# A change to a kernel

A Trainium2 kernel in raw Bass. Each change is traced through the code before it is run; then its result is given, and at the end why.

## The inputs

From the reference program:

~~~python
D_MODEL = 1024
BATCH = 1
SEQ = 256
DEPTH = 1
GRID_W = 64
Q_BLOCK = 128
ROPE_THETA = 10000.0
EPS = 1e-6
H_A = 8
QK_NOPE = 64
QK_ROPE = 32
V_DIM_A = 64
Q_LORA = 256
KV_LORA = 128
H_B = 8
KV_B = 2
HD_B = 64
D_FF = 4 * D_MODEL
PLE_DIM = 256
IN_SPLITS = [Q_LORA, KV_LORA + QK_ROPE, H_B * HD_B, KV_B * HD_B, KV_B * HD_B, D_MODEL, D_MODEL]
D_IN = sum(IN_SPLITS)
DEPTH_2 = 2
BLOCK_Q = 128
D_FF_2 = 2816
GLA_HEADS = 4
GLA_DK = 64
GLA_DV = 128
GLA_GATE_RANK = 16
GLA_GATE_NORMALIZER = 16.0
GLA_CHUNK = 64
FOX_HEADS = 8
FOX_DH = 64
DSA_HEADS = 16
DSA_DH = 64
DSA_LATENT = 256
IDX_HEADS = 8
IDX_DIM = 64
TOPK_MAX = 256
T5_BUCKETS = 32
T5_MAX_DIST = 128
N_EVEN = (DEPTH_2 + 1) // 2
N_ODD = DEPTH_2 // 2
EVEN_SIZES = (GLA_HEADS * GLA_DK, GLA_HEADS * GLA_DK, GLA_HEADS * GLA_DV, GLA_HEADS * GLA_DV, GLA_GATE_RANK,
              FOX_HEADS * FOX_DH, FOX_HEADS * FOX_DH, FOX_HEADS * FOX_DH, FOX_HEADS)
D_IN_EVEN = sum(EVEN_SIZES)
D_IN_ODD = sum(ODD_SIZES)
def setup_inputs(seed=0):
    out = dict(first_inputs(seed))
    for name, value in second_inputs(seed + 1).items():
        if name != "x":
            out[name + "_2"] = value
    return out
def setup_inputs(seed=0):
    import zlib
    import numpy as np
    out = dict(_drawn_inputs(seed))
    spreads = {}
    factors = {'g_mix': 3.051,
     'g_qa': 4.685,
     'g_kva': 3.415,
     'g_qn': 5.531,
     'g_kn': 4.638,
     'g_ple': 3.424,
     'gla_b_gate_2': 4.844,
     'gla_norm_g_2': 3.801,
     'mla_kv_norm_g_2': 7.814,
     'final_norm_g_2': 2.722}
    for name, (base, spread) in spreads.items():
        noise = np.random.default_rng([zlib.crc32(name.encode()), seed]).standard_normal(out[name].shape)
        drawn = base * np.exp(spread * noise) if base else spread * noise
        out[name] = __import__('jax').numpy.asarray(drawn.astype(out[name].dtype))
    for name, factor in factors.items():
        out[name] = (out[name] * factor).astype(out[name].dtype)
    return out
~~~

## The kernel

This version passes the check below. Parts that the changes do not touch are left out, as marked.

~~~python
from contextlib import ExitStack
import concourse.bass as bass
from concourse import mybir
import numpy as np
F = mybir.dt.float32
R = mybir.dt.float32r
ACT = mybir.ActivationFunctionType
ALU = mybir.AluOpType
AX = mybir.AxisListType
# ... lines 10 to 16 stand in the diff
GONE = -3e38
H2 = 2816
def plan():
    out = []
    def cols(tag, w, k, c0, n, kts=None):
        out.append((tag, [(w, 128 * t, c0, n) for t in (kts or range(k))]))
    def wide(tag, w, c0):
        for part in range(2):
            cols(f"{tag}.{part}", w, 8, c0, 512, range(4 * part, 4 * part + 4))
    def halves(*tags):
# ... lines 27 to 52 stand in the diff
    cols("pg0.1", "w_ple_gate", 0, 0, 512, range(4, 8))
# ... lines 54 to 60 stand in the diff
    for g in range(2):
        cols(f"go{g}", "even_in", 8, 1024 + 256 * g, 256)
    cols("qg", "even_in", 8, 0, 256)
    cols("kg", "even_in", 8, 256, 256)
    for n, c0 in (("qf", 1552), ("kf", 2064)):
# ... lines 66 to 82 left out
CONST = dict(ident=(0, 128), tri=(128, 128), ones=(256, 128), tri64=(384, 128), m64=(512, 128), cm=(640, 256),
             cosA=(896, 64), sinA=(960, 64), cosB=(1024, 128), sinB=(1152, 128), hot=(1280, 512), sel=(1792, 1024),
             mhalf=(2816, 16))
NCONST = 2832
GAIN = dict(g_mix=(0, 8), g_qa=(8, 2), g_kva=(10, 1), g_mlp=(11, 8), g_ple=(19, 8), n00=(27, 8), n01=(35, 8),
            n02=(43, 8), n10=(51, 8), n11=(59, 8), n12=(67, 8), g_gla=(75, 1), g_ckv=(76, 2))
NGAIN = 78
# ... lines 90 to 107 left out
        co, si = np.cos(a), np.sin(a)
# ... lines 109 to 129 left out
class Lane:
    def __init__(self, sem):
        self.sem, self.n, self.q, self.seen = sem, 0, [], {}
    def add(self, fn, after, mark=True):
        waits = []
# ... lines 135 to 142 left out
        self.q.append((waits, fn, self.sem if mark else None, 1))
        if mark:
            self.n += 1
            return (self.sem, self.n)
        return None
    def dma(self, out, in_, sem, value, after):
        self.add(lambda e: e.dma_start(out, in_), after, mark=False)
        waits, fn, _, _ = self.q.pop()
        self.q.append((waits, fn, sem, 16))
        return (sem, value)
    def play(self, eng):
        for waits, fn, sem, by in self.q:
# ... lines 155 to 157 left out
            if sem is not None:
                ins.then_inc(sem, by)
def program(nc, W, XIN, PT_IN, CST, GNS, GQK, GFIN, GFIN2, GLAG, FOXB, T5, OUT):
    P = plan()
    with ExitStack() as ctx:
        def sb(name, shape, dt=F):
            return ctx.enter_context(nc.sbuf_tensor(name, shape, dt))
        def sem(name):
            return ctx.enter_context(nc.semaphore(name))
        ps = [ctx.enter_context(nc.psum_tensor(f"ps{i}", [128, 512], F)) for i in range(8)]
        raw = sb("raw", [128, NRAW, CW])
        whi = sb("whi", [128, NHL, CW], R)
        wlo = sb("wlo", [128, NHL, CW], R)
        X = sb("X", [128, 2, D])
        xn = sb("xn", [128, 2, D])
        xnf = xn[:, :, :].rearrange("p t d -> p (t d)")
        hh = sb("hh", [128, 8, S], R)
        hl = sb("hl", [128, 8, S], R)
        cst = sb("cst", [128, NCONST])
        gns = sb("gns", [128, NGAIN])
        pbuf = sb("pbuf", [128, 3, 512])
        ptb = sb("ptb", [128, 2, 512])
        ra = sb("ra", [128, 4096], R)
# ... lines 181 to 186 stand in the diff
        scratch = nc.dram_tensor("t5_rows", [16, 512], F, kind="Internal")
# ... lines 188 to 193 stand in the diff
        s_bias = [sem(f"s_bias{i}") for i in range(3)]
        s_gf = sem("s_gf")
        s_out = sem("s_out")
        def C(name, rows=128):
            o, n = CONST[name]
            return cst[0:rows, o:o + n]
        def G(name):
            o, n = GAIN[name]
            return gns[:, o:o + n]
        def far(o, n):
            return fa[:, o:o + n]
        def rar(o, n):
            return ra[:, o:o + n]
        def vcopy(o, i, *w):
            return VE.add(lambda e: e.tensor_copy(o, i), w)
        def vtt(o, a, b, op, *w):
            return VE.add(lambda e: e.tensor_tensor(o, a, b, op), w)
        def vts(o, a, s1, s2, op0, op1, *w):
            if s2 is None:
                return VE.add(lambda e: e.tensor_scalar(o, a, s1, None, op0), w)
            return VE.add(lambda e: e.tensor_scalar(o, a, s1, s2, op0, op1), w)
        def vstt(o, a, s, b, op0, op1, *w):
            return VE.add(lambda e: e.scalar_tensor_tensor(out=o, in0=a, scalar=s, in1=b, op0=op0, op1=op1), w)
        def vred(o, a, op, *w, negate=False):
            return VE.add(lambda e: e.tensor_reduce(o, a, AX.X, op, negate=negate), w)
        def vrecip(o, a, *w):
            return VE.add(lambda e: e.reciprocal(o, a), w)
        def vset(o, v, *w):
            return VE.add(lambda e: e.memset(o, v), w)
        def act(o, i, f, *w, scale=1.0, bias=None, accum=None):
            if bias is None and accum is None:
                return AC.add(lambda e: e.activation(o, i, f, scale=scale), w)
            if accum is None:
                return AC.add(lambda e: e.activation(o, i, f, bias=bias, scale=scale), w)
            if bias is None:
                return AC.add(lambda e: e.activation(o, i, f, scale=scale, accum_out=accum), w)
            return AC.add(lambda e: e.activation(o, i, f, bias=bias, scale=scale, accum_out=accum), w)
        def ppow(o, a, n, *w):
            ex = C("mhalf")[:, 0:1].to_broadcast([128, n])
            return PO.add(lambda e: e.tensor_tensor(o, a, ex, ALU.pow), w)
        def mm(o, l, r, first, last, *w, mark=False):
            return PE.add(lambda e: e.matmul(o, l, r, start=first, stop=last, skip_group_check=True), w, mark)
        def tp(o, i, *w, mark=False):
            n = i.shape[0]
            ident = C("ident")[0:n, 0:n]
            return PE.add(lambda e: e.transpose(o, i, ident), w, mark)
        free = {b: [] for b in range(8)}
        def all_now():
            return [(l.sem, l.n) for l in (PE, AC, VE, PO) if l.n]
        loaded, ready, used = {}, {}, {}
        width = [sum(n for *_, n in pieces) for _, pieces in P]
        def load(i):
            if i < len(P):
                k = i % NRAW
                loaded[i] = SP.dma(raw[:, k, 0:width[i]], W[i, :, 0:width[i]], s_raw[k], 16 * (i // NRAW + 1),
                                   [ready.get(i - NRAW)])
# ... lines 250 to 256 left out
        def take(tag):
            i = at[0]
            assert P[i][0] == tag, (P[i][0], tag)
            at[0] += 1
            return i
        held = []
        def done(i, tok, hold=False):
            used[i] = tok
            if hold:
                held.append(i + NHL)
            else:
                split(i + NHL)
        def release():
            while held:
                split(held.pop(0))
        def mm3(o, lh, ll, rh, rl, first, last, *w, mark=False):
            mm(o, lh, rh, first, False, *w)
            mm(o, lh, rl, False, False)
            return mm(o, ll, rh, False, last, mark=mark)
        def gemm_b(tag, xh, xl, nk, wd, outs, *w, hold=False):
            i = take(tag)
            s = i % NHL
            w = (ready[i],) + w
            for f, o in enumerate(outs):
                for k in range(nk):
                    c = k * wd + f * 128
                    t = mm3(o, whi[:, s, c:c + 128], wlo[:, s, c:c + 128], xh[:, k, :], xl[:, k, :],
                            k == 0, k == nk - 1, *w, mark=(f == len(outs) - 1 and k == nk - 1))
# ... lines 285 to 291 stand in the diff
            for n, k in enumerate(ks):
                for t in range(2):
                    tk = slice(128 * t, 128 * t + 128)
                    for c, o in enumerate(outs[t]):
                        a = n * wd + c * 512
                        b = min(a + 512, (n + 1) * wd)
                        tok = mm3(o, xh[:, k, tk], xl[:, k, tk], whi[:, s, a:b], wlo[:, s, a:b],
# ... lines 299 to 305 stand in the diff
            gemm_a(tag + ".0", xh, xl, range(4), 512, outs, True, False, *w, [free[b] for b in banks])
            return gemm_a(tag + ".1", xh, xl, range(4, 8), 512, outs, False, True)
        def norm_stat(src, d, junk, o, *w):
# ... lines 309 to 332 left out
        ACC = [[0, 1], [2, 3]]
        accs = [[ps[b][:, :] for b in r] for r in ACC]
        joins = [0]
# ... lines 336 to 345 left out
        def square_half(q, c, rt):
            out = []
            for t in range(2):
                sl = slice(c * 512, (c + 1) * 512)
                junk[t, c] = act(xn[:, t, sl], X[:, t, sl], ACT.Square, rt[t], junk.get((t, c)),
                                 accum=st[:, q + 2 * c + t:q + 2 * c + t + 1])
                out.append(junk[t, c])
            return out
        def turn_half(c, gain, rt, src=X):
# ... lines 355 to 369 left out
        def rms_inv(o, q, *w):
            m = vtt(st[:, q + 4:q + 6], st[:, q:q + 2], st[:, q + 2:q + 4], ALU.add, *w)
            m = vts(st[:, q + 4:q + 6], st[:, q + 4:q + 6], 1.0 / D, EPS, ALU.mult, ALU.add, m)
            return ppow(o, st[:, q + 4:q + 6], 2, m)
        def diagonal(r, tok):
            return [vts(rbb[:, 1, 128 * t:128 * t + 128], C("ident"), r[:, t:t + 1], None, ALU.mult, None, tok, rbd[0])
                    for t in range(2)]
        rbd = [None]
        def spread(dg, b):
            now = all_now()
            for t in range(2):
                y = mm(ps[b][:, 128 * t:128 * t + 128], C("ones"), rbb[:, 1, 128 * t:128 * t + 128], True, True, dg,
                       free[b], mark=(t == 1))
            rbd[0] = y
            y = act(rbb[:, 0, :], ps[b][:, 0:256], ACT.Copy, y, now)
            free[b] = [y]
            return y
        def join(c0, c1, scale, gain):
# ... lines 388 to 399 left out
            def second():
                n1 = turn_half(1, gain, rt1)
                dg = diagonal(r, rtok)
# ... lines 403 to 414 stand in the diff
                    if not i1:
                        i1.append(take(f"{tag}1.1"))
# ... lines 417 to 440 left out
        def opening(tags, banks, J):
# ... lines 442 to 448 left out
            if late is not None:
                n1, dg = J["second"]()
                late()
            ta = b_part(ii[0], range(4, 8), o[0], False, True, n1)
            done(ii[0], ta)
            rbt = spread(dg, 0)
# ... lines 455 to 471 stand in the diff
                    s1[h] = mm(o, hd["q"](t), hd["k"](kl[t]), True, more is None, *w, free[b],
                               mark=(t == 1 and more is None))
                    if more is not None:
# ... lines 475 to 481 stand in the diff
                    e = hd["ev"](ps[b], src, s1[h], ex.get(h - 2))
                    free[b] = [e]
                else:
                    src = ps[b][:, 0:tot]
# ... lines 486 to 512 left out
            def weigh(h):
# ... lines 514 to 522 left out
                if par:
# ... lines 524 to 526 left out
                    outs.append(t)
            for i in range(n + 3):
# ... lines 529 to 551 stand in the diff
        kaT = far(5952, 2048).rearrange("p (h c) -> p h c", h=8)
        va = far(8000, 1024).rearrange("p (t h c) -> p t h c", t=2, h=8)
        qbT = far(9024, 1024).rearrange("p (h c) -> p h c", h=4)
        kbT = far(10048, 512).rearrange("p (h c) -> p h c", h=2)
        kp = far(10560, 192).rearrange("p (t c) -> p t c", t=2)
        gqk = far(10816, 640)
        cqh = rar(0, 512).rearrange("p (k c) -> p k c", k=2)
        cql = rar(512, 512).rearrange("p (k c) -> p k c", k=2)
# ... lines 560 to 578 stand in the diff
        SCA = float(np.float32(96 ** -0.5))
        for t in range(2):
# ... lines 581 to 597 left out
        for t in range(2):
            for c in range(2):
# ... lines 600 to 603 left out
                y = vcopy(va[:, t, 4 * c:4 * c + 4, :],
                          ps[b][:, :].rearrange("p (h c) -> p h c", h=4)[:, :, 64:128], t0)
# ... lines 606 to 630 stand in the diff
            cb = C("cosA")[:, 32 * t:32 * t + 32].unsqueeze(1).to_broadcast([128, 8, 32])
            sb0 = C("sinA")[:, 32 * t:32 * t + 16].unsqueeze(1).to_broadcast([128, 8, 16])
            sb1 = C("sinA")[:, 32 * t + 16:32 * t + 32].unsqueeze(1).to_broadcast([128, 8, 16])
            a = vtt(t1, qv, cb, ALU.mult, qt, wx)
            b = vtt(t2[:, :, 0:16], qv[:, :, 16:32], sb0, ALU.mult)
# ... lines 636 to 642 stand in the diff
        free[0] = [y]
        att = [y]
        for h in range(8):
            b = (4, 5, 6, 7)[h // 2]
            for t in range(2):
                c = 256 * (h % 2) + 128 * t
                t0 = tp(ps[b][0:96, c:c + 128], qa[:, t, 96 * h:96 * h + 96], kt, free[b], mark=(h % 2 == 1 and t == 1))
            if h % 2:
# ... lines 651 to 688 stand in the diff
                for t in range(2):
# ... lines 690 to 700 left out
        free[3] = [y]
        att.append(y)
        def head_a(h):
            return dict(q=lambda t: qaT[0:96, h, 128 * t:128 * t + 128], k=lambda n: kaT[0:96, h, 0:n],
                        v=lambda k: va[:, k, h, :])
        def head_b(h):
            lo = 64 * (h % 2)
            g = h // 4
            return dict(q=lambda t: qbT[lo:lo + 64, h // 2, 128 * t:128 * t + 128],
                        k=lambda n: kbT[lo:lo + 64, g, 0:n],
# ... lines 711 to 765 stand in the diff
            ut[g] = vtt(ul[:, s3, :], fu[:, s, :], uh[:, s3, :].bitcast(F), ALU.subtract, a)
        def down(i, g, cs, first, last):
# ... lines 768 to 770 left out
            for k in range(2):
                for t in range(2):
                    tk = slice(128 * t, 128 * t + 128)
                    for c in cs:
                        a = k * 1024 + c * 512
                        tok = mm3(accs[t][c], u2[0][:, k, tk], u2[1][:, k, tk], whi[:, s, a:a + 512],
                                  wlo[:, s, a:a + 512], first and k == 0, last and k == 1, *w,
                                  mark=(k == 1 and t == 1 and c == cs[-1]))
# ... lines 779 to 794 stand in the diff
                    ii[g] = take(f"{tag}{g}")
                    tok = down(ii[g], g, (0,), False, g == n - 1)
                return tok
            def c1(g):
# ... lines 799 to 810 left out
        def mlp(J):
# ... lines 812 to 819 left out
            def up(g):
                b = 4 + g % 4
# ... lines 822 to 828 stand in the diff
        gf = far(4096, 1024)
        gfd = PO.dma(gf, GFIN.partition_broadcast(128), s_gf, 16, now)
        ph = rar(3072, 512).rearrange("p (k c) -> p k c", k=2)
        pl = rar(3584, 512).rearrange("p (k c) -> p k c", k=2)
        c0, c1 = mlp(J)
        a = act(ph, pf, ACT.Copy, pd)
        pt0 = vtt(pl, pf, ph.bitcast(F), ALU.subtract, a)
        J = join(c0, c1, 1.0, G("g_ple"))
        now = all_now()
        gs = far(0, 2048).rearrange("p (t d) -> p t d", t=2)
# ... lines 839 to 846 left out
        n1, _ = J["second"]()
        pg(1, 0)
        t0 = gemm_a("ple", ph, pl, range(2), 1024, accs, True, True, pt0, [free[b] for b in range(4)])
        tg = [pg(0, 1, n1)]
        Y = far(5120, 2048).rearrange("p (t d) -> p t d", t=2)
# ... lines 852 to 874 left out
        tok = pg(1, 1)
        n0 = turn_half(0, G("n00"), yt0, Y)
        sq = ple_squares(0, xt0, yt0)
# ... lines 878 to 896 left out
        J = dict(n0=n0, second=second, r=r12, rtok=m, late=late)
        def swiglu(layer, half, J):
# ... lines 899 to 918 left out
            def up(g):
                bk = 4 + 2 * (g % 2)
                o = [[ps[bk + j][:, 0:256], ps[bk + j][:, 256:512]] for j in range(2)]
                ya = end_a(g, gemm_b(f"{a}{g}", hh, hl, 8, 256, o[0], free[bk], hold=True))
# ... lines 923 to 929 stand in the diff
            for f in c1:
                tok = f()
# ... lines 932 to 935 left out
        nm = norm_t(lambda t: X[:, t, :], D, G("n01"), hh, hl, xr, (PE.sem, PE.n), banks=(4, 5, 6, 7))
        now = all_now()
# ... lines 938 to 957 left out
        mh = rar(0, 2048).rearrange("p (k c) -> p k c", k=8)
        ml = rar(2048, 2048).rearrange("p (k c) -> p k c", k=8)
        t0 = gemm_a("small", hh, hl, range(8), 24, [[ps[0][:, 0:24]], [ps[1][:, 0:24]]], True, True, nm, free[0], free[1])
# ... lines 961 to 969 left out
        free[2] = [g1]
# ... lines 971 to 978 left out
        fx = [vtt(sm_[:, t, 16:24], sm_[:, t, 16:24], fb8[:, :], ALU.add, sy, IN) for t in range(2)]
        lg = log_sigmoid(gk.rearrange("p t c -> p (t c)"), ps[3][:, :], ga, ge, t0)
        free[3] = [lg]
# ... lines 982 to 984 left out
        t0 = wide_a("vg", hh, hl, (4, 5))
# ... lines 986 to 1000 left out
        free[2] = [y]
# ... lines 1002 to 1007 left out
        t0 = gemm_b("qg", hh, hl, 8, 256, [ps[0][:, 0:256], ps[0][:, 256:512]], free[0])
        yq = vstt(qd.rearrange("p r c -> p (r c)"), ps[0][:, :], 0.125, eG.rearrange("p r c -> p (r c)"),
                  ALU.mult, ALU.mult, t0, e1)
        free[0] = [yq]
        t0 = gemm_b("kg", hh, hl, 8, 256, [ps[1][:, 0:256], ps[1][:, 256:512]], free[1])
        yk = vtt(kdc.rearrange("p r c -> p (r c)"), ps[1][:, :], enG.rearrange("p r c -> p (r c)"), ALU.mult, t0, e2)
        ye = vtt(ke.rearrange("p r c -> p (r c)"), ps[1][:, :], eE.rearrange("p r c -> p (r c)"), ALU.mult, e3)
        free[1] = [ye]
        mm(ps[3][0:8, 0:256], lf[:, 0, :], cst[:, CONST["tri"][0]:CONST["tri"][0] + 256], True, False, lff, free[3])
        t0 = mm(ps[3][0:8, 128:256], lf[:, 1, :], C("tri"), False, True, mark=True)
        yf = vts(nFT, ps[3][0:8, 0:256], -1.0, None, ALU.mult, None, t0)
        free[3] = [yf]
        mm(ps[3][:, 0:8], C("tri"), lf[:, 0, :], True, True, free[3])
        mm(ps[3][:, 8:16], C("ones"), lf[:, 0, :], True, False)
        t0 = mm(ps[3][:, 8:16], C("tri"), lf[:, 1, :], False, True, mark=True)
        yF = vcopy(Ft, ps[3][:, 0:16].rearrange("p (t c) -> p t c", t=2), t0)
        free[3] = [yF]
# ... lines 1025 to 1044 left out
        free[6] = [y]
# ... lines 1046 to 1087 left out
        now = all_now()
# ... lines 1089 to 1092 left out
        for n, (nme, dst, sc) in enumerate((("qf", qf, 0.125), ("kf", kf, 1.0))):
# ... lines 1094 to 1100 left out
        t0 = wide_a("vf", hh, hl, (4, 5))
# ... lines 1102 to 1116 left out
        c0, c1 = proj_halves("eo", mh, ml, gm, at2)
        J = join(c0, c1, 1.0, G("n02"))
        c0, c1 = swiglu(0, 1, J)
        J = join(c0, c1, 0.5, G("n10"))
        c0, c1 = swiglu(1, 0, J)
        xr = plain_join(c0, c1, 0.5)
        nm = norm_t(lambda t: X[:, t, :], D, G("n11"), hh, hl, xr, (PE.sem, PE.n), banks=(4, 5, 6, 7))
        now = all_now()
# ... lines 1125 to 1139 left out
        t0 = mm(ps[0][0:16, :], t5s[:, :], C("hot", 32), True, True, IN, free[0], mark=True)
        y = vcopy(fa[0:16, 10592:11104], ps[0][0:16, :], t0, now)
        free[0] = [y]
        t5w = PO.dma(scratch.ap(), fa[0:16, 10592:11104], s_t5w, 16, [y])
        t0 = gemm_a("ckv", hh, hl, range(8), 256, [[ps[1][:, 0:256]], [ps[2][:, 0:256]]], True, True, nm, free[1], free[2])
# ... lines 1145 to 1149 left out
        t0 = gemm_a("kwi", hh, hl, range(8), 72, [[ps[3][:, 0:72]], [ps[0][:, 0:72]]], True, True, free[3], free[0])
# ... lines 1151 to 1167 left out
        free[3] = [y]
# ... lines 1169 to 1228 left out
        t0 = gemm_a("uv", ch, cl, range(2), 1024, accs, True, True, [free[b] for b in range(4)])
# ... lines 1230 to 1236 left out
        ba, bu = {}, {}
# ... lines 1238 to 1256 left out
                        k=lambda n: kT[lo:lo + 64, h // 2, 0:n],
                        v=lambda k: vv[:, k, 64 * h:64 * h + 64], ev=ev)
# ... lines 1259 to 1265 stand in the diff
        q = 128 + 16 * (joins[0] % 4)
        rt0 = add_half(0, 0.5, c0())
        sq = square_half(q, 0, rt0)
        for f in c1:
            tok = f()
# ... lines 1271 to 1300 left out
    for layer in range(2):
        for half in range(2):
# ... lines 1303 to 1310 left out
    for i, (_, pieces) in enumerate(P):
        c = 0
        for name, r0, c0, n in pieces:
# ... lines 1314 to 1345 left out
~~~

## The check

Each version is built for the chip and then run in the instruction-level simulator with its race detector on. The run must end, and the outputs must be finite and agree with the reference within bounds. A version can fail by a data race, a semaphore race, a deadlock, NaN or inf, wrong values, a read of memory that it has not written, or a refusal by the build. The simulator fills memory that was never written with NaN and refuses most reads of bytes that still belong to an earlier tile.

## Change 1, to the kernel above

~~~diff
--- before.py
+++ after.py
@@ -10,7 +10,7 @@
 S = 256
 D = 1024
 CW = 2048
-NRAW = 3
+NRAW = 2
 NHL = 4
 EPS = 1e-6
 NEG = -1e30
@@ -27,26 +27,28 @@
         for part in range(2):
             for tag, w, c0 in tags:
                 cols(f"{tag}.{part}", w, 8, c0, 512, range(4 * part, 4 * part + 4))
-    def grouped(n, ups, tag, w):
+    def grouped(n, lag, ups, tag, w):
         for g in range(n):
             for u, src, c0 in ups:
                 cols(f"{u}{g}", src, 8, c0 + 256 * g, 256)
-            if 1 <= g < n - 2:
-                cols(f"{tag}{g - 1}", w, 0, 0, 1024, (2 * g - 2, 2 * g - 1))
+            if lag <= g < n - 3 + lag:
+                cols(f"{tag}{g - lag}", w, 0, 0, 1024, (2 * (g - lag), 2 * (g - lag) + 1))
         for g in range(n - 3, n):
             cols(f"{tag}{g}", w, 0, 0, 1024, (2 * g, 2 * g + 1))
-    wide("z0", "w_in", 0)
-    wide("z1", "w_in", 512)
+    def gates(*gs):
+        for g in gs:
+            cols(f"gate{g}", "w_in", 8, 1184 + 256 * g, 256)
+    halves(("z0", "w_in", 0), ("z1", "w_in", 512))
     cols("z2", "w_in", 8, 1024, 160)
+    gates(0, 1)
     cols("wqb", "w_qb", 2, 0, 768)
     cols("wkvb", "w_kvb", 1, 0, 1024)
-    for g in range(8):
-        cols(f"gate{g}", "w_in", 8, 1184 + 256 * g, 256)
+    gates(2, 3, 4, 5, 6, 7)
     for c in range(2):
         cols(f"oa{c}", "w_oa", 4, 512 * c, 512)
         cols(f"ob{c}", "w_ob", 4, 512 * c, 512)
     halves(("o0", "w_o", 0), ("o1", "w_o", 512))
-    grouped(16, [("up", "w_up", 0)], "dn", "w_down")
+    grouped(16, 2, [("up", "w_up", 0)], "dn", "w_down")
     cols("pg0.0", "w_ple_gate", 0, 0, 512, range(4))
     cols("pg1.0", "w_ple_gate", 0, 512, 512, range(4))
     cols("ple", "w_ple", 2, 0, 1024)
@@ -54,7 +56,7 @@
     cols("pg1.1", "w_ple_gate", 0, 512, 512, range(4, 8))
     def ffn(layer, half):
         a, b = f"ffn_in{layer}{half}", f"ffn_out{layer}{half}"
-        grouped(11, [(f"fa{layer}{half}.", a, 0), (f"fb{layer}{half}.", a, H2)], f"fd{layer}{half}.", b)
+        grouped(11, 1, [(f"fa{layer}{half}.", a, 0), (f"fb{layer}{half}.", a, H2)], f"fd{layer}{half}.", b)
     ffn(0, 0)
     out.append(("small", [("even_in", 128 * t, c, n) for t in range(8) for c, n in ((1536, 16), (3088, 8))]))
     wide("vg", "even_in", 512)
@@ -181,6 +183,7 @@
         fa = sb("fa", [128, 11456])
         st = sb("st", [128, 256])
         rbb = sb("rbb", [128, 2, 256])
+        fx = sb("fx", [128, 2048])
         gw = sb("gw", [17, 256])
         fb8 = sb("fb8", [128, 8])
         t5s = sb("t5s", [32, 16])
@@ -188,6 +191,7 @@
         PE, AC, VE, PO, SP = [Lane(sem(n)) for n in ("s_pe", "s_act", "s_dve", "s_pool", "s_sp")]
         s_raw = [sem(f"s_raw{i}") for i in range(NRAW)]
         s_in = sem("s_in")
+        s_first = sem("s_first")
         s_x = sem("s_x")
         s_misc = sem("s_misc")
         s_t5w = sem("s_t5w")
@@ -285,7 +289,7 @@
                     w = ()
             done(i, t, hold)
             return t
-        def gemm_a(tag, xh, xl, ks, wd, outs, first, last, *w):
+        def gemm_a(tag, xh, xl, ks, wd, outs, first, last, *w, hold=False):
             i = take(tag)
             s = i % NHL
             w = (ready[i],) + w
@@ -299,7 +303,7 @@
                                   first and n == 0, last and n == len(ks) - 1, *w,
                                   mark=(n == len(ks) - 1 and t == 1 and c == len(outs[t]) - 1))
                         w = ()
-            done(i, tok)
+            done(i, tok, hold)
             return tok
         def wide_a(tag, xh, xl, banks, *w):
             outs = [[ps[b][:, :]] for b in banks]
@@ -403,12 +407,13 @@
                 release()
                 return n1, dg
             return dict(x=rt0 + rt1, n0=n0, second=second, r=r, rtok=rtok)
-        def proj_halves(tag, xh, xl, *w):
+        def proj_halves(tag, xh, xl, w0, w1):
             for c in range(2):
-                gemm_a(f"{tag}{c}.0", xh, xl, range(4), 512, [[accs[0][c]], [accs[1][c]]], True, False, *w,
+                gemm_a(f"{tag}{c}.0", xh, xl, range(4), 512, [[accs[0][c]], [accs[1][c]]], True, False, w0,
                        [free[ACC[t][c]] for t in range(2)])
             def c0():
-                return gemm_a(f"{tag}0.1", xh, xl, range(4, 8), 512, [[accs[0][0]], [accs[1][0]]], False, True)
+                return gemm_a(f"{tag}0.1", xh, xl, range(4, 8), 512, [[accs[0][0]], [accs[1][0]]], False, True, w1,
+                              hold=True)
             i1 = []
             def c1(ks):
                 def f():
@@ -455,17 +460,17 @@
             tb = b_part(ii[1], range(4, 8), o[1], False, True)
             done(ii[1], tb)
             return ta, tb, rbt
-        def attention(heads, causal, oh, ol, *w):
+        def attention(heads, causal, oh, ol, *w, fill=lambda n: None, outs=None):
             n = len(heads)
             stt = xnf[:, 0:1024].rearrange("p (s c) -> p s c", s=2)
             off = (0, 128) if causal else (0, 256)
             kl = (128, 256) if causal else (256, 256)
             tot = off[1] + kl[1]
-            s1, s2, p3, pt, pv, ex, pair = {}, {}, {}, {}, {}, {}, {}
-            outs = []
+            s1, s2, p3, pt, pv, ex = {}, {}, {}, {}, {}, {}
+            outs = [] if outs is None else outs
             def scores(h):
                 hd = heads[h]
-                b = h % 3
+                b = h % 2
                 for t in range(2):
                     o = ps[b][:, off[t]:off[t] + kl[t]]
                     more = hd.get("more")
@@ -475,7 +480,7 @@
                         s1[h] = mm(o, more(t)[0], more(t)[1], False, True, mark=(t == 1))
             def soft(h):
                 hd = heads[h]
-                b = h % 3
+                b = h % 2
                 sl = h % 3
                 if hd.get("ev") is not None:
                     src = stt[:, h % 2, 0:tot]
@@ -529,23 +534,38 @@
                 if i < n:
                     scores(i)
                     soft(i)
+                    fill(2)
                 if 2 <= i < n + 2:
                     turn(i - 2)
+                    fill(1)
                 if i >= 3:
                     weigh(i - 3)
+                    fill(2)
             return outs
-        SPX = AC.dma(X[:, :, :], XIN.rearrange("(t p) d -> p t d", p=128), s_x, 16, [])
+        xv = XIN.rearrange("(t p) d -> p t d", p=128)
+        XT = [[SP.dma(X[:, :, 512 * c:512 * c + 512], xv[:, :, 512 * c:512 * c + 512], s_x, 16 * c + 16, [])] * 2
+              for c in range(2)]
+        n = CONST["ident"][1]
+        AC.dma(cst[:, 0:n], CST[:, 0:n], s_first, 16, [])
+        FIRST = AC.dma(gns[:, :], GNS, s_first, 32, [])
+        for i in range(NRAW):
+            load(i)
         k = 0
-        for o, a in ((cst[:, :], CST), (gns[:, :], GNS), (fa[:, 10816:11456], GQK.partition_broadcast(128)),
+        for o, a in ((cst[:, n:NCONST], CST[:, n:NCONST]), (fa[:, 10816:11456], GQK.partition_broadcast(128)),
                      (gw[:, :], GLAG), (fb8[:, :], FOXB.partition_broadcast(128)), (t5s[:, :], T5)):
             k += 16
             PO.dma(o, a, s_in, k, [])
         IN = (s_in, k)
-        for i in range(NRAW):
-            load(i)
+        q = 128
+        joins[0] = 1
+        n0 = turn_half(0, G("g_mix"), [XT[0][0], FIRST])
+        n1 = turn_half(1, G("g_mix"), [XT[1][0], FIRST])
+        sq = square_half(q, 0, XT[0]) + square_half(q, 1, XT[1])
         for i in range(NHL):
             split(i)
-        n1 = norm_t(lambda t: X[:, t, :], D, G("g_mix"), hh, hl, SPX, IN)
+        rX = st[:, q + 6:q + 8]
+        rXt = rms_inv(rX, q, sq, IN)
+        dg = diagonal(rX, rXt)
         z = far(0, 2368).rearrange("p (t c) -> p t c", t=2)
         qa = far(2368, 1536).rearrange("p (t c) -> p t c", t=2)
         qaT = far(3904, 2048).rearrange("p (h c) -> p h c", h=8)
@@ -560,19 +580,138 @@
         ckh = rar(1024, 256).rearrange("p (k c) -> p k c", k=1)
         ckl = rar(1280, 256).rearrange("p (k c) -> p k c", k=1)
         zt = []
-        for c, bs in ((0, (4, 5)), (1, (6, 7))):
-            t0 = wide_a(f"z{c}", hh, hl, bs, n1)
-            for t in range(2):
-                y = act(z[:, t, 512 * c:512 * c + 512], ps[bs[t]][:, :], ACT.Copy, t0)
-                free[bs[t]] = [y]
-                zt.append(y)
+        ZB = [[4, 6], [5, 7]]
+        for part in range(2):
+            for c in range(2):
+                tz = gemm_a(f"z{c}.{part}", hh, hl, range(4 * part, 4 * part + 4), 512,
+                            [[ps[ZB[t][c]][:, :]] for t in range(2)], part == 0, part == 1, (n0, n1)[part],
+                            [free[ZB[t][c]] for t in range(2)] if part == 0 else None)
+                if part == 0:
+                    continue
+                for t in range(2):
+                    b = ZB[t][c]
+                    y = act(z[:, t, 512 * c:512 * c + 512], ps[b][:, :], ACT.Copy, tz, rXt, scale=rX[:, t:t + 1])
+                    free[b] = [y]
+                    zt.append(y)
+        rbt = spread(dg, 2)
         t0 = gemm_a("z2", hh, hl, range(8), 160, [[ps[0][:, 0:160]], [ps[1][:, 0:160]]], True, True, free[0], free[1])
         for t in range(2):
-            y = act(z[:, t, 1024:1184], ps[t][:, 0:160], ACT.Copy, t0)
+            y = act(z[:, t, 1024:1184], ps[t][:, 0:160], ACT.Copy, t0, scale=rX[:, t:t + 1])
             free[t] = [y]
             zt.append(y)
-        ncq = norm_t(lambda t: z[:, t, 0:256], 256, G("g_qa"), cqh, cql, zt, banks=(2,))
-        nck = norm_t(lambda t: z[:, t, 256:384], 128, G("g_kva"), ckh, ckl, zt, (PE.sem, PE.n), banks=(3,))
+        sg = [fx[:, 512 * g:512 * g + 512] for g in range(4)] + [xnf[:, 512 * g:512 * g + 512] for g in range(4)]
+        gt = {}
+        rbc = rbb[:, 0, :].unsqueeze(1).to_broadcast([128, 2, 256])
+        def two(a):
+            return a.rearrange("p (h c) -> p h c", h=2)
+        def gate(g, b, *w):
+            i = take(f"gate{g}")
+            s = i % NHL
+            for f in range(2):
+                for k in range(8):
+                    c = k * 256 + f * 128
+                    t0 = mm3(ps[b][:, 256 * f:256 * f + 256], whi[:, s, c:c + 128], wlo[:, s, c:c + 128], hh[:, k, :],
+                             hl[:, k, :], k == 0, k == 7, ready[i], free[b], mark=(f == 1 and k == 7))
+                    if (f, k) != (1, 7):
+                        yield
+            y = vtt(two(sg[g]), two(ps[b][:, :]), rbc, ALU.mult, t0, rbt, *w)
+            free[b] = [y]
+            y = act(sg[g], sg[g], ACT.Exp, y, scale=-1.0)
+            y = vts(sg[g], sg[g], 1.0, None, ALU.add, None, y)
+            gt[g] = vrecip(sg[g], sg[g], y)
+            done(i, t0)
+            yield
+        for t in range(2):
+            a0 = act(xnf[:, 384 * t:384 * t + 256], z[:, t, 0:256], ACT.Square, zt, sq, accum=st[:, t:t + 1])
+            a1 = act(xnf[:, 384 * t + 256:384 * t + 384], z[:, t, 256:384], ACT.Square, accum=st[:, 2 + t:3 + t])
+        m = [vts(st[:, 4:6], st[:, 0:2], 1.0 / 256, EPS, ALU.mult, ALU.add, a1),
+             vts(st[:, 6:8], st[:, 2:4], 1.0 / 128, EPS, ALU.mult, ALU.add)]
+        r = ppow(st[:, 8:12], st[:, 4:8], 4, m)
+        qk = [z[:, t, 416:1056].rearrange("p (h c) -> p h c", c=64) for t in range(2)]
+        pb = pbuf[:, :, :].rearrange("p s c -> p (s c)")
+        hsq = []
+        for t in range(2):
+            a = act(pb[:, 640 * t:640 * t + 640], z[:, t, 416:1056], ACT.Square, zt)
+            hsq.append(a)
+        yn = []
+        for t in range(2):
+            yn.append(vts(xnf[:, 384 * t:384 * t + 256], z[:, t, 0:256], st[:, 8 + t:9 + t], None, ALU.mult, None, r))
+            yn.append(vts(xnf[:, 384 * t + 256:384 * t + 384], z[:, t, 256:384], st[:, 10 + t:11 + t], None, ALU.mult, None))
+        hs = [vred(st[:, 64 + 10 * t:74 + 10 * t], pb[:, 640 * t:640 * t + 640].rearrange("p (h c) -> p h c", c=64),
+                   ALU.add, hsq[t]) for t in range(2)]
+        m = vts(st[:, 84:104], st[:, 64:84], 1.0 / 64, EPS, ALU.mult, ALU.add, hs)
+        rh = ppow(st[:, 104:124], st[:, 84:104], 20, m)
+        for _ in gate(0, 6):
+            pass
+        for k in range(2):
+            for t in range(2):
+                c = k * 256 + t * 128
+                tq = tp(ps[2][:, c:c + 128], xnf[:, 384 * t + 128 * k:384 * t + 128 * k + 128], yn, free[2],
+                        mark=(k == 1 and t == 1))
+        for t in range(2):
+            tk = tp(ps[3][:, 128 * t:128 * t + 128], xnf[:, 384 * t + 256:384 * t + 384], free[3], mark=(t == 1))
+        ncq = []
+        hs = [act(cqh[:, k, :], ps[2][:, 256 * k:256 * k + 256], ACT.Copy, tq, scale=G("g_qa")[:, k:k + 1]) for k in range(2)]
+        for k in range(2):
+            ncq.append(vstt(cql[:, k, :], ps[2][:, 256 * k:256 * k + 256], G("g_qa")[:, k:k + 1], cqh[:, k, :].bitcast(F),
+                            ALU.mult, ALU.subtract, hs))
+        free[2] = [ncq[-1]]
+        a = act(ckh[:, 0, :], ps[3][:, 0:256], ACT.Copy, tk, scale=G("g_kva")[:, 0:1])
+        nck = vstt(ckl[:, 0, :], ps[3][:, 0:256], G("g_kva")[:, 0:1], ckh[:, 0, :].bitcast(F), ALU.mult, ALU.subtract, a)
+        free[3] = [nck]
+        ytr = [ncq, nck]
+        kd = ptb[:, :, 0:256]
+        kdt = []
+        def by_head(t, *w):
+            rb = st[:, 104 + 10 * t:114 + 10 * t].unsqueeze(2).to_broadcast([128, 10, 64])
+            a = vtt(qk[t], qk[t], rb, ALU.mult, rh)
+            return vtt(z[:, t, 416:1056], z[:, t, 416:1056], gqk, ALU.mult, a, IN)
+        def axes(t, a, *w):
+            def ptt(o, x, y, op, *w):
+                return PO.add(lambda e: e.tensor_tensor(o, x, y, op), w)
+            co = C("cosB")[:, 64 * t:64 * t + 64].unsqueeze(1).to_broadcast([128, 10, 64])
+            t1 = pb[:, 0:640].rearrange("p (h c) -> p h c", c=64)
+            t2 = pb[:, 640:1280].rearrange("p (h c) -> p h c", c=64)
+            ws = [ptt(t1, qk[t], co, ALU.mult, a, *w)]
+            x4 = qk[t].rearrange("p h (r c d) -> p h r c d", r=2, c=2)
+            t4 = t2.rearrange("p h (r c d) -> p h r c d", r=2, c=2)
+            s4 = C("sinB")[:, 64 * t:64 * t + 64].rearrange("p (r c d) -> p r c d", r=2, c=2)
+            for half in range(2):
+                for rc in range(2):
+                    sn = s4[:, rc, half, :].unsqueeze(1).to_broadcast([128, 10, 16])
+                    ws.append(ptt(t4[:, :, rc, half, :], x4[:, :, rc, 1 - half, :], sn, ALU.mult))
+            return ws
+        def axes_end(t, ws):
+            t1 = pb[:, 0:640].rearrange("p (h c) -> p h c", c=64)
+            t2 = pb[:, 640:1280].rearrange("p (h c) -> p h c", c=64)
+            a = vtt(qk[t], t1, t2, ALU.add, ws)
+            for j in range(2):
+                for d in range(2):
+                    kdt.append(vcopy(kd[:, t, 128 * j + 64 * d:128 * j + 64 * d + 64],
+                                     z[:, t, 928 + 64 * j:992 + 64 * j], a))
+            return a
+        def rope(x, n, cos, sin, t1, t2, *w):
+            a = vtt(t1, x, cos, ALU.mult, *w)
+            b = vtt(t2[:, :, 0, :], x[:, :, 1, :], sin[:, :, 0, :], ALU.mult, *w)
+            c = vtt(t2[:, :, 1, :], x[:, :, 0, :], sin[:, :, 1, :], ALU.mult, *w)
+            return vtt(x, t1, t2, ALU.add, a, b, c)
+        a = by_head(0)
+        ws = axes(0, a, hs)
+        vz = vset(kp[:, :, 0:64], 0.0)
+        kt = []
+        tmp = xnf
+        wx = [vz, ytr, IN]
+        for t in range(2):
+            src = z[:, t, 384:416].rearrange("p (n c d) -> p n c d", n=1, c=2)
+            dst = kp[:, t, 64:96].rearrange("p (n c d) -> p n c d", n=1, c=2)
+            co = C("cosA")[:, 32 * t:32 * t + 32].rearrange("p (n c d) -> p n c d", n=1, c=2)
+            si = C("sinA")[:, 32 * t:32 * t + 32].rearrange("p (n c d) -> p n c d", n=1, c=2)
+            cp = vcopy(dst, src, zt)
+            wx = [rope(dst, 1, co, si, tmp[:, 0:32].rearrange("p (n c d) -> p n c d", n=1, c=2),
+                       tmp[:, 32:64].rearrange("p (n c d) -> p n c d", n=1, c=2), cp, wx)]
+            kt.append(wx)
+        for _ in gate(1, 7):
+            pass
         outs = [[ps[4][:, :], ps[5][:, 0:256]], [ps[6][:, :], ps[7][:, 0:256]]]
         t0 = gemm_a("wqb", cqh, cql, range(2), 768, outs, True, True, ncq, [free[b] for b in (4, 5, 6, 7)])
         qt = []
@@ -606,25 +745,8 @@
                 free[b] = [y]
                 qt.append(y)
         done(i, t0)
-        def rope(x, n, cos, sin, t1, t2, *w):
-            a = vtt(t1, x, cos, ALU.mult, *w)
-            b = vtt(t2[:, :, 0, :], x[:, :, 1, :], sin[:, :, 0, :], ALU.mult, *w)
-            c = vtt(t2[:, :, 1, :], x[:, :, 0, :], sin[:, :, 1, :], ALU.mult, *w)
-            return vtt(x, t1, t2, ALU.add, a, b, c)
-        vz = vset(kp[:, :, 0:64], 0.0)
-        kt = []
-        tmp = xnf
-        wx = [vz, ncq, nck, qt]
-        for t in range(2):
-            src = z[:, t, 384:416].rearrange("p (n c d) -> p n c d", n=1, c=2)
-            dst = kp[:, t, 64:96].rearrange("p (n c d) -> p n c d", n=1, c=2)
-            co = C("cosA")[:, 32 * t:32 * t + 32].rearrange("p (n c d) -> p n c d", n=1, c=2)
-            si = C("sinA")[:, 32 * t:32 * t + 32].rearrange("p (n c d) -> p n c d", n=1, c=2)
-            cp = vcopy(dst, src, zt)
-            r = rope(dst, 1, co, si, tmp[:, 0:32].rearrange("p (n c d) -> p n c d", n=1, c=2),
-                     tmp[:, 32:64].rearrange("p (n c d) -> p n c d", n=1, c=2), cp, wx)
-            wx = [r]
-            kt.append(r)
+        qrt = []
+        for t in range(2):
             qv = qa[:, t, :].rearrange("p (h c) -> p h c", c=96)[:, :, 64:96]
             t1 = tmp[:, 0:256].rearrange("p (h c) -> p h c", h=8)
             t2 = tmp[:, 256:512].rearrange("p (h c) -> p h c", h=8)
@@ -636,7 +758,13 @@
             c = vtt(t2[:, :, 16:32], qv[:, :, 0:16], sb1, ALU.mult)
             r = vtt(qv, t1, t2, ALU.add, a, b, c)
             wx = [r]
-            kt.append(r)
+            qrt.append(r)
+        kt.append(qrt)
+        a = axes_end(0, ws)
+        b = by_head(1)
+        ws = axes(1, b, a, kdt)
+        for _ in gate(2, 2):
+            pass
         for t in range(2):
             t0 = tp(ps[0][0:96, 128 * t:128 * t + 128], kp[:, t, :], kt, free[0], mark=(t == 1))
         y = vcopy(kaT[64:96, :, :], ps[0][64:96, 0:256].unsqueeze(1).to_broadcast([32, 8, 256]), t0)
@@ -651,38 +779,9 @@
                 y = act(qaT[0:96, h - 1:h + 1, :], ps[b][0:96, :].rearrange("p (h c) -> p h c", h=2), ACT.Copy, t0)
                 free[b] = [y]
                 att.append(y)
-        qk = [z[:, t, 416:1056].rearrange("p (h c) -> p h c", c=64) for t in range(2)]
-        sq = tmp[:, 0:1280].rearrange("p (t c) -> p t c", t=2)
-        toks = []
-        for t in range(2):
-            a = vtt(sq[:, t, :], z[:, t, 416:1056], z[:, t, 416:1056], ALU.mult, wx, kt)
-            toks.append(vred(st[:, 64 + 10 * t:74 + 10 * t], sq[:, t, :].rearrange("p (h c) -> p h c", c=64), ALU.add, a))
-        m = vts(st[:, 84:104], st[:, 64:84], 1.0 / 64, EPS, ALU.mult, ALU.add, toks)
-        r = ppow(st[:, 104:124], st[:, 84:104], 20, m)
-        kd = tmp[:, 1280:1792].rearrange("p (t c) -> p t c", t=2)
-        kdt = []
-        for t in range(2):
-            rb = st[:, 104 + 10 * t:114 + 10 * t].unsqueeze(2).to_broadcast([128, 10, 64])
-            a = vtt(qk[t], qk[t], rb, ALU.mult, r)
-            a = vtt(z[:, t, 416:1056], z[:, t, 416:1056], gqk, ALU.mult, a, IN)
-            co = C("cosB")[:, 64 * t:64 * t + 64].unsqueeze(1).to_broadcast([128, 10, 64])
-            t1 = tmp[:, 0:640].rearrange("p (h c) -> p h c", c=64)
-            t2 = tmp[:, 640:1280].rearrange("p (h c) -> p h c", c=64)
-            b = vtt(t1, qk[t], co, ALU.mult, a, toks)
-            ws = [b]
-            for half in range(2):
-                x4 = qk[t].rearrange("p h (r c d) -> p h r c d", r=2, c=2)
-                t4 = t2.rearrange("p h (r c d) -> p h r c d", r=2, c=2)
-                s4 = C("sinB")[:, 64 * t:64 * t + 64].rearrange("p (r c d) -> p r c d", r=2, c=2)
-                for rc in range(2):
-                    sn = s4[:, rc, half, :].unsqueeze(1).to_broadcast([128, 10, 16])
-                    ws.append(vtt(t4[:, :, rc, half, :], x4[:, :, rc, 1 - half, :], sn, ALU.mult, a))
-            a = vtt(qk[t], t1, t2, ALU.add, ws)
-            toks = [a]
-            for j in range(2):
-                for d in range(2):
-                    kdt.append(vcopy(kd[:, t, 128 * j + 64 * d:128 * j + 64 * d + 64],
-                                     z[:, t, 928 + 64 * j:992 + 64 * j], a))
+        axes_end(1, ws)
+        for _ in gate(3, 3):
+            pass
         for j in range(2):
             b = 1 + j
             for pr in range(2):
@@ -711,55 +810,71 @@
                         v=lambda k: z[:, k, 1056 + 64 * g:1120 + 64 * g])
         oh = rar(0, 2048).rearrange("p (k c) -> p k c", k=8)
         ol = rar(2048, 2048).rearrange("p (k c) -> p k c", k=8)
-        at1 = attention([head_a(h) for h in range(8)] + [head_b(h) for h in range(8)], False,
-                        lambda j: oh[:, j, :], lambda j: ol[:, j, :], att, qt)
-        now = all_now()
-        sg = far(0, 4096).rearrange("p (k c) -> p k c", k=16)
-        gt = []
-        for g in range(8):
-            b = g % 4
-            t0 = gemm_b(f"gate{g}", hh, hl, 8, 256, [ps[b][:, 0:256], ps[b][:, 256:512]], n1, free[b])
-            y = act(sg[:, 2 * g:2 * g + 2, :], ps[b][:, :].rearrange("p (h c) -> p h c", h=2), ACT.Sigmoid, t0, now)
-            free[b] = [y]
-            gt.append(y)
-        mt = []
-        ma = far(4096, 2048).rearrange("p (s c) -> p s c", s=4)
+        ma = far(2368, 1024).rearrange("p (s c) -> p s c", s=2)
+        at1 = []
+        def out_half(nm, c, n, banks):
+            i = take(f"{nm}{c}")
+            s = i % NHL
+            toks = []
+            for f in range(4):
+                b = banks[f // 2]
+                for k in range(4):
+                    a = k * 512 + f * 128
+                    t0 = mm3(ps[b][:, 256 * (f % 2):256 * (f % 2) + 256], whi[:, s, a:a + 128], wlo[:, s, a:a + 128],
+                             oh[:, 4 * n + k, :], ol[:, 4 * n + k, :], k == 0, k == 3, ready[i],
+                             at1[4 * n:4 * n + 4], free[b], mark=(k == 3 and f % 2 == 1))
+                    if (f, k) != (3, 3):
+                        yield
+                if f % 2:
+                    toks.append(t0)
+            done(i, t0, hold=True)
+            out_tok[nm, c] = toks
+            yield
+        out_tok = {}
+        def between():
+            for g in range(4, 8):
+                yield from gate(g, (2, 7)[g % 2], wx)
+            yield from out_half("oa", 0, 0, (2, 7))
+        other = between()
+        def fill(n):
+            for _ in range(n):
+                next(other, None)
+        attention([head_a(h) for h in range(8)] + [head_b(h) for h in range(8)], False,
+                  lambda j: oh[:, j, :], lambda j: ol[:, j, :], att, qt, fill=fill, outs=at1)
+        fill(200)
+        release()
         last_g = (PE.sem, PE.n)
-        for c in range(2):
-            toks = []
-            for n, nm in enumerate(("oa", "ob")):
-                i = take(f"{nm}{c}")
-                s = i % NHL
-                for f in range(4):
-                    b = (4, 5)[f // 2] if n == 0 else (6, 7)[f // 2]
-                    for k in range(4):
-                        a = k * 512 + f * 128
-                        t0 = mm3(ps[b][:, 256 * (f % 2):256 * (f % 2) + 256], whi[:, s, a:a + 128], wlo[:, s, a:a + 128],
-                                 oh[:, 4 * n + k, :], ol[:, 4 * n + k, :], k == 0, k == 3, ready[i], at1, free[b],
-                                 mark=(k == 3 and f % 2 == 1))
-                    if f % 2:
-                        toks.append(t0)
-                done(i, t0)
+        for _ in out_half("ob", 0, 1, (0, 1)):
+            pass
+        mt = [[], []]
+        def merge(c, ba, bb):
             for f2 in range(2):
                 fs = 4 * c + 2 * f2
-                m1, m2 = ma[:, 2 * f2, :], ma[:, 2 * f2 + 1, :]
-                a = vtt(m1, ps[4 + f2][:, :], sg[:, fs:fs + 2, :].rearrange("p a b -> p (a b)"), ALU.mult, toks[f2], gt, now, mt)
-                b = vtt(m2, ps[6 + f2][:, :], sg[:, 8 + fs:10 + fs, :].rearrange("p a b -> p (a b)"), ALU.mult, toks[2 + f2])
-                free[4 + f2], free[6 + f2] = [a], [b]
+                g = 2 * c + f2
+                m1, m2 = ma[:, 0, :], ma[:, 1, :]
+                a = vtt(m1, ps[ba[f2]][:, :], sg[g], ALU.mult, out_tok["oa", c][f2], gt[g], mt[0], mt[1], att, last_g)
+                b = vtt(m2, ps[bb[f2]][:, :], sg[4 + g], ALU.mult, out_tok["ob", c][f2], gt[4 + g])
+                free[ba[f2]], free[bb[f2]] = [a], [b]
                 a = vtt(m1, m1, m2, ALU.add, a, b)
                 hv = hh[:, fs:fs + 2, :].rearrange("p a b -> p (a b)")
                 b = act(hv, m1, ACT.Copy, a, last_g)
-                mt.append(vtt(hl[:, fs:fs + 2, :].rearrange("p a b -> p (a b)"), m1, hv.bitcast(F), ALU.subtract, b))
-        c0, c1 = proj_halves("o", hh, hl, mt)
+                mt[c].append(vtt(hl[:, fs:fs + 2, :].rearrange("p a b -> p (a b)"), m1, hv.bitcast(F), ALU.subtract, b))
+        merge(0, (2, 7), (0, 1))
+        release()
+        for _ in out_half("oa", 1, 0, (3, 4)):
+            pass
+        release()
+        for _ in out_half("ob", 1, 1, (5, 6)):
+            pass
+        merge(1, (3, 4), (5, 6))
+        release()
+        c0, c1 = proj_halves("o", hh, hl, mt[0], mt[1])
         J = join(c0, c1, 1.0, G("g_mlp"))
         uh = rar(0, 1536).rearrange("p (s c) -> p s c", s=3)
         ul = rar(1536, 1536).rearrange("p (s c) -> p s c", s=3)
         fr = far(0, 1024).rearrange("p (s c) -> p s c", s=2)
         fu = far(1024, 1024).rearrange("p (s c) -> p s c", s=2)
-        rbc = rbb[:, 0, :].unsqueeze(1).to_broadcast([128, 2, 256])
         ud, ut = {}, {}
-        def two(a):
-            return a.rearrange("p (h c) -> p h c", h=2)
         def u_split(g, y):
             s, s3 = g % 2, g % 3
             a = act(uh[:, s3, :], fu[:, s, :], ACT.Copy, y, ud.get(g - 3))
@@ -779,16 +894,16 @@
                         w = ()
             ud[g] = tok
             return tok
-        def layer_body(n, J, open_, up, tag):
+        def layer_body(n, lag, open_, up, tag):
             ud.clear()
             ut.clear()
             g0 = open_()
             for g in range(n):
                 if g >= g0:
                     up(g)
-                if 1 <= g < n - 2:
-                    i = take(f"{tag}{g - 1}")
-                    done(i, down(i, g - 1, (0, 1), g == 1, False))
+                if lag <= g < n - 3 + lag:
+                    i = take(f"{tag}{g - lag}")
+                    done(i, down(i, g - lag, (0, 1), g == lag, False))
             ii = {}
             def c0():
                 for g in range(n - 3, n):
@@ -822,7 +937,7 @@
                 t0 = gemm_b(f"up{g}", hh, hl, 8, 256, [ps[b][:, 0:256], ps[b][:, 256:512]], free[b], hold=True)
                 up1_end(g, t0, now, rbt)
                 release()
-            return layer_body(16, J, open_, up, "dn")
+            return layer_body(16, 2, open_, up, "dn")
         now = all_now()
         pf = far(2048, 512).rearrange("p (k c) -> p k c", k=2)
         pd = PO.dma(pf, PT_IN.rearrange("(k p) c -> p k c", p=128), s_misc, 16, now)
@@ -923,7 +1038,7 @@
                 release()
                 end_b(g, ya, gemm_b(f"{b}{g}", hh, hl, 8, 256, o[1], free[bk + 1], hold=True))
                 release()
-            return layer_body(11, J, open_, up, f"fd{layer}{half}.")
+            return layer_body(11, 1, open_, up, f"fd{layer}{half}.")
         c0, c1 = swiglu(0, 0, J)
         def plain_join(c0, c1, scale, *w):
             xr = add_half(0, scale, [c0(), *w])
@@ -1259,7 +1374,7 @@
         for h in range(3):
             bias_load(h)
         at3 = attention([head_d(h) for h in range(16)], True, lambda j: mh[:, j, :], lambda j: ml[:, j, :], dt, uvt)
-        c0, c1 = proj_halves("oo", mh, ml, at3)
+        c0, c1 = proj_halves("oo", mh, ml, at3, at3)
         J = join(c0, c1, 1.0, G("n12"))
         c0, c1 = swiglu(1, 1, J)
         gfd = PO.dma(gf, GFIN2.partition_broadcast(128), s_gf, 32, all_now())
~~~

### Trace

1. Hunks in order.
 - `NRAW` goes from 3 to 2. The plan gains `lag`, `gates` and `halves` for z0/z1.
 - A new SBUF tensor `fx` [128,2048] and a new semaphore `s_first`.
 - `gemm_a` gains `hold`; `proj_halves` takes `w0, w1`.
 - `attention` uses score banks 0/1 instead of 0..2, plus `fill` and `outs`.
 - X now loads in two column halves on the SP queue, both on `s_x`. `cst` is split between the ACT queue (`s_first`) and the Pool queue (`s_in`).
 - The first norm becomes `turn_half` twice, with 1/rms applied when z leaves PSUM (banks 4..7, then 0/1).
 - Gates become a generator writing `sg` in `fx` and `xnf`. Rope B moves to Pool through `pbuf`; `kd` moves to `ptb`.
 - `out_half` and `merge` replace the output loop, with `ma` at fa 2368. `layer_body` gains `lag`.

2. Space and names. `raw` loses one slot of 2048*4 = 8192 B per partition, and `fx` adds 2048*4 = 8192 B, so the net change is zero. `fx` is rebound later by `fx = [vtt(sm_...)`. The slices in `sg` are taken before that, so the rebinding is harmless.

3. Weight order. `halves` gives z0.0, z1.0, z0.1, z1.1, and the `part`, `c` loops take them in that order. Then come z2, gate0, gate1, wqb, wkvb, gate2, gate3, gate4..7, oa0, ob0, oa1, ob1, matching the calls; the `take` of wkvb is in left-out lines. With NHL = 4, oa0 needs `done` of gate4, ob0 of gate5, oa1 of gate6 and ob1 of gate7. All come first. o0.0 needs oa0, which is held and then freed by `release()` after `fill(200)`. No cycle appears.

4. Lag 2 with n = 16. The plan emits dn(g-2) for 2 <= g < 15, so dn0..dn12, then dn13..15. `layer_body` has the same bounds. `u_split(g)` writes slot g%3 after `ud.get(g - 3)`. At g = 3 that is ud[0], set in trip 2; at g = 15 it is ud[12], set in trip 14. Three slots are enough. For n = 11 and lag 1 the range 1 <= g < 9 is the old one.

5. The X load, by hand:
 `XT = [[SP.dma(X[:, :, 512 * c:512 * c + 512], ..., s_x, 16 * c + 16, [])] * 2 for c in range(2)]`.
 DMA 0 gets token (s_x, 16) and DMA 1 gets (s_x, 32). Both have an empty `after` list, so SP issues them back to back with nothing between. Each is queued with `(waits, fn, sem, 16)`, so each adds 16 to `s_x`.
 The consumers are `turn_half(0, G("g_mix"), [XT[0][0], FIRST])` and `square_half(q, 0, XT[0])`. `square_half` visibly passes `rt[t]` to an ACT read of X columns 0..511. That token asks for `s_x >= 16` only.
 Question: can that 16 be reached without DMA 0 being complete?

6. The Trainium skill's DMA page says that each participating engine posts its own +1, that completion is not FIFO per issuing engine, and that two in-flight DMAs sharing one semaphore let the lower wait pass early. With all 16 engines in use, ten increments from DMA 0 and six from DMA 1 also give 16, while six engines' shares of columns 0..511 may not have landed. Being on one queue does not put all of DMA 0's increments before DMA 1's. `FIRST` cannot close this: it counts two ACT-queue DMAs on `s_first`. No SP wait precedes the second DMA. So the wait for 16 can be met by different increments.

7. Do the other shared counters have the same shape? `s_first` has two DMAs, but its only printed wait is on `FIRST`, 32 = 2*16, the full total. `s_in` has five DMAs and the token `IN = (s_in, k)` with k = 80, also the total. `s_raw[k]` has one semaphore per slot; `load` waits on `ready.get(i - NRAW)` before reusing it. Of the new printed loads, only `s_x` has a wait at an intermediate count while a later increment is in flight. Before the change, `SPX` was one DMA waited on at 16, so the fault is new.

8. The constants other than `ident` stay on `s_in`. `rms_inv(rX, q, sq, IN)` puts IN on the VE op, and `ppow` on Pool follows that op's token, so `mhalf` has landed. `ones` is read in `spread` behind `dg`, which waits on rXt and so on IN. `ident` and gains come under FIRST. These are closed.

9. `hs` is rebound from the reductions to the `cqh` copies before `axes(0, a, hs)`. Could Pool then overwrite `pb` under the reductions? `a` comes from `by_head(0)`, which waits on `rh`, and `rh` follows `m`, which waited on both reductions. Closed. `axes(1, b, a, kdt)` waits for the VE add that read `pb`.

10. `xnf` reuse. `gate(4)` writes `sg[4]` = xnf[0:512] behind `wx`. That is the last q rope; the first rope waited on `ytr`, which follows the transposes reading xnf. `ma` at fa 2368..3391 overlays `qa`. `merge` passes `att`, so the q transposes are over.

11. Fill count. Four gates of 16 steps and one `out_half` of 16 make 80. The attention loop gives 16*2 + 16 + 16*2 = 80. oa0 starts at step 65. The fills through trip 13 total 28 + 12 + 22 = 62, so step 65 falls in trip 14, after heads 0..10 are weighed. The four pairs it needs are visible in `at1[0:4]` provided `weigh` appends one token per pair; `if par:` fits, though its lines are left out. Banks 2 and 7 are guarded by `free`; the banks of `turn` and `weigh` are not printed.

12. Weighing. The rest of the rewrite closes where its lines are printed. The one open fault is the `s_x >= 16` wait in steps 5 and 6: two unordered DMAs feed one counter and a consumer waits at half the total. It is met at the very start of the program, and is a property of the increments rather than of later values. An early read of X would be its consequence, as a data race, but the ambiguous wait comes first. The forecast is a semaphore race. The remaining doubt is whether the detector treats transfers on one queue as completing in order.

Verdict before the run: it fails with a semaphore race (chance of passing: 22 in 100).

### Result

The version failed with a semaphore race.

~~~text
SemaphoreRace: PE (I-507) waits for semaphore $109 s_x >= 16, which can be met by SP (I-52) (incremented it to 16) and also by SP (I-53) (incremented it to 32): on hardware the wait may pass after either.
~~~

## Trying a fix

Steps 5 and 6 found it: PE (I-507) waits for `s_x >= 16`, which SP I-52 and SP I-53, the two `XT` DMAs, can both satisfy. Each half needs its own counter; waiting for 32 would give up the early start on half 0. No second printed wait has this slip.

~~~diff
--- before.py
+++ after.py
@@ -194,4 +194,5 @@
         s_first = sem("s_first")
         s_x = sem("s_x")
+        s_x1 = sem("s_x1")
         s_misc = sem("s_misc")
         s_t5w = sem("s_t5w")
@@ -544,5 +545,5 @@
             return outs
         xv = XIN.rearrange("(t p) d -> p t d", p=128)
-        XT = [[SP.dma(X[:, :, 512 * c:512 * c + 512], xv[:, :, 512 * c:512 * c + 512], s_x, 16 * c + 16, [])] * 2
+        XT = [[SP.dma(X[:, :, 512 * c:512 * c + 512], xv[:, :, 512 * c:512 * c + 512], (s_x, s_x1)[c], 16, [])] * 2
               for c in range(2)]
         n = CONST["ident"][1]
~~~

With `s_x` fed only by the first half and `s_x1` only by the second, each wait for 16 is the full count of one DMA. Consumers take their semaphore from the `XT` token, so they follow. One more semaphore should fit. The remaining risk is a later fault hidden by this early stop, chiefly in the interleaved gates, the Pool rope or the left-out bank choices of `turn` and `weigh`. Chance of passing: 72 in 100.

The patched version passed the check.

The run confirms that separate counters remove the semaphore race and that the rest of the change passes this check; the patched version was not run on a chip. The patch cures the fault: each wait now asks for the full count of one DMA. It gives up no overlap and no part of the change, and costs one more semaphore. Making the second `XT` DMA wait for the first would also do, at the price of their overlap.

## Why change 1 failed

The rule that decides the case comes from the Trainium skill's DMA page: while two DMAs on one semaphore are in flight together, a wait for the first one's count does not show that it has landed, since the engines of both add to one count. A chip could be harmed: the same page records stale data on trn2 from this pattern. Before the change one DMA, `SPX`, loaded `X`, and its 16 was the whole count.

The trace in hindsight. The forecast was right. Steps 5 and 6 decided it, and both hold. Step 7's comparison agrees with the printed tokens: `s_first` at 32 of 32, `s_in` at 80 of 80. Step 11's 80 steps and 62 fills recount correctly. The first result settles step 12's doubt for this wait: the detector does not treat the increments of these two transfers on one queue as landing in order. The pass of the patched version bears out step 12's view that this was the one open fault. Steps 3 and 11 leaned on left-out lines for the wkvb `take` and for `weigh`. The body of `turn_half`, which presumably holds the PE reader, is left out too.

To carry over. When one load is split into several DMAs on one semaphore, check each wait below the total: unless the later DMA is ordered after that wait or after the earlier one's completion, its per-engine increments can fill the lower count, even on the same queue.
